# A change to a kernel

A Trainium2 kernel in raw Bass. Each change is traced through the code before it is run; then its result is given, and at the end why.

## The inputs

From the reference program:

~~~python
D_MODEL = 1024
BATCH = 1
SEQ = 256
DEPTH = 1
D_A = D_MODEL
K_A = 3
D_B = D_MODEL
K_B = 31
N_MEM = 256
N_HEADS = 4
HEAD_DIM = D_MODEL // N_HEADS
D_ATT = N_HEADS * HEAD_DIM
N_BRANCH = 3
D_FF = 2816
K_F = 3
EPS = 1e-6
IN_SPLITS = (3 * D_A, 3 * D_A + 2 * D_B, 3 * D_A + 2 * D_B + D_ATT)
D_IN = 3 * D_A + 2 * D_B + D_ATT + N_BRANCH * D_MODEL
DEPTH_2 = 2
GRID_W = 64
HEAD_DIM_2 = 64
Q_BLOCK = 128
ROPE_THETA = 10000.0
A_HEADS = 8
A_KV_HEADS = 2
B_HEADS = 8
B_Q_RANK = 384
B_KV_RANK = 256
B_NOPE = 64
B_ROPE = 32
B_V = 64
C_HEADS = 16
C_WIN_ROWS = 8
C_WIN_COLS = 16
D_FF_2 = 4 * D_MODEL
A_Q = A_HEADS * HEAD_DIM_2
A_KV = A_KV_HEADS * HEAD_DIM_2
EVEN_SPLITS = (A_Q, A_Q + A_KV, A_Q + 2 * A_KV, A_Q + 2 * A_KV + B_Q_RANK,
               A_Q + 2 * A_KV + B_Q_RANK + B_KV_RANK)
EVEN_IN = A_Q + 2 * A_KV + B_Q_RANK + B_KV_RANK + B_ROPE
MIX_WIDTH = A_HEADS * HEAD_DIM_2 + B_HEADS * B_V
C_WIDTH = C_HEADS * HEAD_DIM_2
N_EVEN = (DEPTH_2 + 1) // 2
def setup_inputs(seed=0):
    out = dict(first_inputs(seed))
    for name, value in second_inputs(seed + 1).items():
        if name != "x":
            out[name + "_2"] = value
    return out
def setup_inputs(seed=0):
    import zlib
    import numpy as np
    out = dict(_drawn_inputs(seed))
    spreads = {}
    factors = {'norm_mem_g': 8.0,
     'b_gate': 8.0,
     'conv_b_bias': 3.004,
     'ln_b_g': 6.469,
     'ln_b_b': 6.22,
     'norm_ffn_g': 3.825,
     'norm_mix_2': 3.0,
     'ev_a_q_norm_2': 8.0,
     'ev_a_k_norm_2': 8.0,
     'ev_b_q_norm_2': 8.0,
     'ev_b_kv_norm_2': 8.0,
     'od_rpb_2': 5.035}
    for name, (base, spread) in spreads.items():
        noise = np.random.default_rng([zlib.crc32(name.encode()), seed]).standard_normal(out[name].shape)
        drawn = base * np.exp(spread * noise) if base else spread * noise
        out[name] = __import__('jax').numpy.asarray(drawn.astype(out[name].dtype))
    for name, factor in factors.items():
        out[name] = (out[name] * factor).astype(out[name].dtype)
    return out
~~~

## The kernel

This version passes the check below. Parts that the changes do not touch are left out, as marked.

~~~python
from contextlib import ExitStack
import concourse.bass as bass
from concourse import mybir
F32 = mybir.dt.float32
F32R = mybir.dt.float32r
ACT = mybir.ActivationFunctionType
ALU = mybir.AluOpType
AX = mybir.AxisListType
P = 128
S = 256
T = S // P
D = 1024
# ... lines 13 to 16 left out
BW = 512
# ... lines 18 to 25 left out
MEM_HEADS, MEM_HD = 4, 256
A_HEADS, A_KV, B_HEADS, HD = 8, 2, 8, 64
B_NOPE, B_ROPE = 64, 32
B_QK = B_NOPE + B_ROPE
B_Q_RANK, B_KV_RANK = 384, 256
EV_IN = 1440
Z_K, Z_V, Z_CQ, Z_CKV, Z_KR = 512, 640, 768, 1152, 1408
C_HEADS = 16
GRID_W = 64
RPB_H, RPB_W = 15, 31
FAR = 1.0e30
V_CONVB, V_CONVA, V_MIX, V_MEM, V_GATE, V_CBIAS, V_LNG, V_LNB, V_FFN = 0, 31, 34, 35, 36, 39, 40, 41, 42
# ... lines 38 to 43 left out
G_QK = G_F2A + 2 * FP
G_V, G_ODO = G_QK + 8, G_QK + 12
# ... lines 46 to 50 left out
PHASES = [
# ... lines 52 to 58 left out
    ("qk", {0: 2, 1: 2, 2: 2, 3: 2}), ("v", HIGH4), ("att3", HEADS16), ("od_out", HIGH4),
# ... lines 60 to 75 left out
def two_blocks(nc, d, out):
    with ExitStack() as ctx:
# ... lines 78 to 89 left out
        o_up = sb("o_up", [P, 4 * S], F32R)
        o_low = sb("o_low", [P, 4 * S], F32R)
        kreg = sb("kreg", [P, 2048])
        vreg = sb("vreg", [P, 2048])
        qreg = sb("qreg", [P, 2048])
        gates = sb("gates", [P, 3 * KD * S])
        merged = sb("merged", [P, KD * S])
        UP = K_B - 1 + S
# ... lines 98 to 104 left out
        ps = ctx.enter_context(nc.psum_tensor("ps", [P, 8, BW], F32))
# ... lines 106 to 124 left out
        v_tok = vreg[:, :].rearrange("p (t n) -> p t n", t=T)
# ... lines 126 to 130 left out
        kvb = qreg[:, :].rearrange("p (t n) -> p t n", t=T)
# ... lines 132 to 138 left out
        dumped = (o_up, o_low)
# ... lines 140 to 142 left out
        rpb = misc[:, 0:16 * 219].rearrange("p (h n) -> p h n", h=C_HEADS)
        bias = gates[:, 0:16 * 384].rearrange("p (h j k) -> p h j k", h=C_HEADS, j=6)
        prob = work[:, 512:2048].rearrange("p (b t n) -> p b t n", b=3, t=T)
        UNIT_Q, UNIT_K, UNIT_V, UNIT = 0, 512, 1024, 1536
# ... lines 147 to 169 left out
        qk_hi, qk_lo, v_hi, v_lo, v_zero = sem("qk_hi"), sem("qk_lo"), sem("v_hi"), sem("v_lo"), sem("v_zero")
# ... lines 171 to 177 left out
        norm_sum, ln_dg, ln_bc = sem("norm_sum"), sem("ln_dg"), sem("ln_bc")
        h_sq, h_ss, h_ms, h_r, h_n = sem("h_sq"), sem("h_ss"), sem("h_ms"), sem("h_r"), sem("h_n")
        l_sq, l_ms, l_r, l_x, l_tr, l_hi = sem("l_sq"), sem("l_ms"), sem("l_r"), sem("l_x"), sem("l_tr"), sem("l_hi")
        rope_a, rope_b, ev_tr, bias_step = sem("rope_a"), sem("rope_b"), sem("ev_tr"), sem("bias_step")
        out_done = sem("out_done")
        block = ctx.enter_context(nc.Block())
        def heads_mem():
            units = [dict(q=(qreg[:, BW * h:BW * h + BW], P, BW), k=(kreg[:, BW * h:BW * h + BW], P, BW),
                          v=v_tok[:, :, h * MEM_HD:(h + 1) * MEM_HD], rows=(slice(0, P),),
                          chunks=(((0, 0), (S, S)),)) for h in range(MEM_HEADS)]
            return units
        def heads_even():
            both = (slice(0, HD), slice(HD, P))
            units = [dict(q=(qT_a[:, S * c:S * c + S], P, S), k=(kT_a, P, S),
                          v=z[:, :, Z_V:Z_V + P].rearrange("p t (h n) -> p t h n", h=2), rows=both,
                          chunks=(((0, 0),), ((0, 0),))) for c in range(A_HEADS // 2)]
            for unit in units[2:]:
                unit["same_keys"] = True
            rows = (slice(0, B_QK),) * 2
            units += [dict(q=(kreg[0:B_QK, BW * c:BW * c + BW], B_QK, BW), k=(vreg[0:B_QK, BW * c:BW * c + BW], B_QK, BW),
                           v=kvb.rearrange("p t (h n) -> p t h n", h=B_HEADS)[:, :, 2 * c:2 * c + 2, HD:P], rows=rows,
                           chunks=(((0, 0),), ((S, S),))) for c in range(B_HEADS // 2)]
# ... lines 200 to 208 stand in the diff
            "att3": (heads_odd(), 2, 12, 20, True, 2),
        }
        HEADS, PAIRS = 16, 8
        OUT = {"att2": G_EVO, "att3": G_ODO}
        O_BASE = {"att2": 4, "att3": 12}
        WEIGHTS_HI = {"att2": {7: G_EVO + 3, 11: G_F2A}, "att3": {1: G_ODO + 2, 7: G_ODO + 3, 11: G_F2B}}
        WEIGHTS_LO_POOL = {"att2": {0: G_EVO + 1, 4: G_EVO + 2}, "att3": {4: G_ODO + 2, 9: G_ODO + 3, 13: G_F2B}}
        WEIGHTS_LO_DVE = {"att2": {10: G_EVO + 3, 14: G_F2A}, "att3": {}}
        def shared_side(name, u):
            return name == "att2" and u in (2, 3)
        def values_ready(name, u):
            return {"att1": u + 1, "att2": 5 + u - (1 if u == 2 else 2 if u > 2 else 0), "att3": 11 + u}[name]
# ... lines 221 to 231 stand in the diff
                return part[:, UNIT_V:UNIT_V + T * 256].rearrange("p (t h n) -> p t h n", t=T, h=4)[:, :, 0:3:2, 0:HD]
            return qk, (unit["v"], v_place(hi_part), v_place(lo_part))
        @block.sync
        def _(sp):
            x_rows = d["x"].rearrange("(t p) n -> p t n", p=P)
            for t in range(T):
                sp.dma_start(x[:, t, :], x_rows[:, t, :]).then_inc(x_in[t], 16)
            def load(g, src, kk, i=0):
                n = src.shape[-1]
                if g >= R or not isinstance(i, int):
                    sp.wait_ge(lo_ready[g % R], g // R + i)
                sp.dma_start(raw[:, g % R, 0:kk * n].rearrange("p (k n) -> p k n", k=kk),
                             src).then_inc(raw_in[g % R], 16)
            def cols(w, c0):
                return d[w].rearrange("(k p) n -> p k n", p=P)[:, :, bass.ds(c0, 256)]
            def rows(w, k0, kk):
                return d[w].rearrange("(k p) n -> p k n", p=P)[:, bass.ds(k0, kk), :]
            for j, c0 in enumerate((3 * D, 4 * D, 5 * D)):
                load(G_UGQ + j, cols("w_in", c0), KD)
            with sp.Fori(1, 4) as i:
                for j, c0 in enumerate((3 * D, 4 * D, 5 * D)):
                    load(G_UGQ + j, cols("w_in", c0 + 256 * i), KD, i)
# ... lines 254 to 266 left out
            for i in range(4):
                load(G_WO + i, rows("w_o", 2 * i, 2), 2)
            load(G_FFN1, cols("w_up", 0), KD)
            load(G_FFN1 + 1, cols("w_up", D_FF), KD)
            with sp.Fori(0, FG - 1) as i:
                load(G_FFN1 + 2, cols("w_up", 256 * i + 256), KD, i)
                load(G_FFN1 + 3, cols("w_up", D_FF + 256 * i + 256), KD, i)
                load(G_FFN1 + 4, rows("w_down", 2 * i, 2), 2, i)
            load(G_EV - 1, rows("w_down", 2 * FG - 2, 2), 2)
            for i in range(8):
                load(G_EV + i, rows("ev_w_in", i, 1), 1)
            for i in range(3):
                load(G_UQ + i, rows("uq", i, 1), 1)
            load(G_UKV, rows("ukv", 0, 2), 2)
            for i in range(4):
                load(G_EVO + i, rows("ev_w_out", 2 * i, 2), 2)
            def ffn2(g0, up, down):
                load(g0, cols(up, 0), KD)
                with sp.Fori(0, (FP - 1) // 3) as i:
                    for j in range(3):
                        load(g0 + 1 + 2 * j, cols(up, 768 * i + 256 * (j + 1)), KD, 2 * i)
                        load(g0 + 2 + 2 * j, rows(down, 6 * i + 2 * j, 2), 2, 2 * i)
                load(g0 + 2 * FP - 1, rows(down, 2 * FP - 2, 2), 2)
# ... lines 290 to 295 left out
            for i in range(4):
                load(G_V + i, d["od_w_qkv"].rearrange("(k p) n -> p k n", p=P)[:, 2 * i:2 * i + 2, 2 * D:3 * D], 2)
            for i in range(4):
                load(G_ODO + i, rows("od_w_out", 2 * i, 2), 2)
# ... lines 300 to 306 left out
        def _(pool):
# ... lines 308 to 325 left out
            def lower(places):
                for src, up, low in places:
                    last = nc.gpsimd.tensor_tensor(out=low, in0=src, in1=up.bitcast(F32), op=ALU.subtract)
# ... lines 329 to 337 left out
            def lo(g, i=0):
                pool.wait_ge(hi_ready, g + 1 + R * i)
                nc.gpsimd.tensor_tensor(out=wlo[:, g % R, :], in0=raw[:, g % R, :], in1=whi[:, g % R, :].bitcast(F32),
                                        op=ALU.subtract).then_inc(lo_ready[g % R], 1)
            def attention(name):
                units, H, u0, n0, biased, k = ATT[name]
                for part, u in (("qk", 0), ("v", 0), ("qk", 1), ("qk", 2), ("v", 1), ("qk", 3), ("v", 2), ("v", 3)):
                    pool.wait_ge(qk_hi if part == "qk" else v_hi, u + 1)
                    qk, v = unit_parts(u, units[u], H)
                    if part == "qk":
                        lower(qk).then_inc(qk_lo, 1)
                    else:
                        lower([v]).then_inc(v_lo, 1)
                    if part == "qk" and u == 3:
# ... lines 352 to 354 left out
            def woven_heads(name):
                units, H, u0, n0, biased, k = ATT[name]
                def queries_keys(u):
                    pool.wait_ge(qk_hi, u0 + u + 1)
                    lower(unit_parts(u, units[u], H)[0]).then_inc(qk_lo, 1)
                def values(u):
# ... lines 361 to 364 left out
                    elif name == "att3":
                        for b in (4, 6):
                            pool.wait_ge(bank_read[b], USES["v"][b] + 1)
                    src, up, low = unit_parts(u, units[u], H)[1]
                    nc.gpsimd.tensor_copy(up, src).then_inc(v_hi, 1)
                    pool.wait_ge(v_hi, values_ready(name, u))
                    lower([(src, up, low)]).then_inc(v_lo, 1)
                pieces = []
                queries_keys(0)
                queries_keys(1)
                values(0)
                values(1)
                for i in range(HEADS):
# ... lines 378 to 384 left out
                    if i % 2 == 0 and u + 2 < PAIRS:
                        queries_keys(u + 2)
# ... lines 387 to 391 left out
            for c in CONV_POOL:
                pool.wait_ge(glu, 2 + c // 2)
                dst = conv[:, c * S:(c + 1) * S]
                for k in range(K_B):
                    src, w = misc[:, c * UP + k:c * UP + k + S], gain(V_CONVB + k, c)
                    if k == 0:
                        nc.gpsimd.tensor_scalar(dst, src, w, gain(V_CBIAS, c), ALU.mult, ALU.add).then_inc(pool_tap, 1)
                    else:
                        tap = work[:, S * (k % 2):S * (k % 2) + S]
                        nc.gpsimd.tensor_scalar(tap, src, w, None, ALU.mult).then_inc(pool_mul, 1)
# ... lines 402 to 427 left out
            for half in range(2):
                src = bass.AP(d["rpb_rev"].tensor, (5 - half) * RPB_W + 15 - 63,
                              [[1, GRID_W], [RPB_H * RPB_W, C_HEADS], [1, 219]])
                pool.dma_start(rpb[64 * half:64 * half + 64], src).then_inc(rpb_in, 16)
            pool.wait_ge(rpb_in, 32)
            steps = 0
            for h in range(C_HEADS):
# ... lines 435 to 448 left out
            woven_heads("att3")
# ... lines 450 to 452 left out
        def _(act):
            def hi(g, i=0):
                if isinstance(i, int):
                    g, i = g + R * i, 0
                    if g >= G_END:
                        return
                act.wait_ge(raw_in[g % R], 16 * (g // R + 1) + 16 * i)
                if g >= R:
                    act.wait_ge(slot_used, g - R + 1 + R * i)
                nc.scalar.activation(whi[:, g % R, :], raw[:, g % R, :], ACT.Copy).then_inc(hi_ready, 1)
            def squares(name, src, ready=None):
                n = NORMS.index(name)
                for b in range(2 * T):
# ... lines 466 to 469 left out
                    last = nc.scalar.activation(dumped[t][:, half], src[:, t, half], ACT.Square,
# ... lines 471 to 479 left out
            def square_of_rows(name, t, m, dump=None):
                c = T * NORMS.index(name) + t
                half = slice(BW * m, BW * m + BW)
                rows = dumped[t][:, half] if dump is None else dump[:, D * t + BW * m:D * t + BW * m + BW]
                last = nc.scalar.activation(rows, x[:, t, half], ACT.Square, accum_out=ss[:, c, m:m + 1])
# ... lines 485 to 498 left out
            def split_upper(unit_places):
                for src, upper, _lower in unit_places:
                    last = nc.scalar.activation(upper, src, ACT.Copy)
                return last
            def queries_keys(name, u):
                units, H, u0, n0, biased, k = ATT[name]
                if u >= 2:
                    act.wait_ge(at_s, n0 + H * (u - 1))
                split_upper(unit_parts(u, units[u], H)[0]).then_inc(qk_hi, 1)
            def values(name, u):
                units, H, u0, n0, biased, k = ATT[name]
                if u >= 2:
                    act.wait_ge(at_v, n0 + H * (u - 1))
                split_upper([unit_parts(u, units[u], H)[1]]).then_inc(v_hi, 1)
            def zeros_beside_values(parts):
                for part in parts:
                    gap = part[:, UNIT_V:UNIT_V + T * 256].rearrange("p (t n) -> p t n", t=T)[:, :, HD:P]
                    nc.scalar.activation(gap, ident[:, :].rearrange("p (t n) -> p t n", t=T), ACT.Copy,
                                         scale=0.0).then_inc(v_zero, 1)
# ... lines 518 to 525 left out
            def exponentials(name, i):
                units, H, u0, n0, biased, k = ATT[name]
                act.wait_ge(at_nm, n0 + i + 1)
                for t in range(T):
                    src = bsc[:, i % 2, t, :] if biased else bank(i % 2, t * S, t * S + S)
                    last = nc.scalar.activation(bank(i % 2, t * S, t * S + S), src, ACT.Exp,
                                                bias=att_nmax[:, 2 * (i % 2) + t:2 * (i % 2) + t + 1],
                                                scale=-1.0 if biased else 1.0,
                                                accum_out=att_sum[:, 16 * t + i:16 * t + i + 1])
                last.then_inc(at_e, 1)
            def attention(name):
                units, H, u0, n0, biased, k = ATT[name]
                N = len(units)
                for i in range(N + 3):
                    n = n0 + i
                    if i < N:
                        exponentials(name, i)
                    if 2 <= i < N + 2:
                        act.wait_ge(at_t, n - 1)
                        if i >= 4:
                            act.wait_ge(at_v, n - 3)
                        nc.scalar.activation(unit_hi[i % 2][:, PT], bank(2 + i % 2), ACT.Copy).then_inc(at_h, 1)
                    if i == 1:
                        queries_keys(name, 3)
                    if i >= 4 and i - 2 < N:
                        values(name, i - 2)
                act.wait_ge(at_v, n0 + N)
                for b in range(4):
                    nc.scalar.activation(p_hi[:, BW * b:BW * (b + 1)], bank(4 + b), ACT.Copy).then_inc(o_hi, 1)
            def woven_heads(name, late=None):
                units, H, u0, n0, biased, k = ATT[name]
                def output_upper(u):
                    act.wait_ge(at_v, n0 + 2 * u + 2)
                    if u >= 4:
                        act.wait_ge(slot_used, OUT[name] + (u - 4) // 2 + 1)
                    nc.scalar.activation(o_up[:, S * u:S * u + S] if u < 4 else o_up[:, S * (u - 4):S * (u - 4) + S],
                                         bank(3, 0, S), ACT.Copy).then_inc(o_hi, 1)
# ... lines 563 to 577 stand in the diff
                        if i - at in (0, 2):
                            hi_half(g, (i - at) // 2)
                    if i + 2 < HEADS:
                        exponentials(name, i + 2)
                output_upper(PAIRS - 1)
                hi(OUT[name] + 5)
            act.dma_start(vec_rows, d["vecs"]).then_inc(vec_in, 16)
            act.dma_start(mem_rows, d["mem"].rearrange("(t p) n -> p t n", p=P)).then_inc(mem_in, 16)
            squares("n_mix", x, lambda b: act.wait_ge(x_in[b // 2], 16))
            act.wait_ge(vec_tr, 1)
            nc.scalar.activation(vec[:, :], bank(0, 0, KD * NV), ACT.Copy).then_inc(bank_read[0], 1)
            act.wait_ge(bank_read[0], 1)
            norm_upper("n_mix", p_hi)
            hi(0)
            hi(1)
            hi(2)
            squares("n_mem", mem_rows, lambda b: act.wait_ge(mem_in, 16))
            U = USES["ugq"]
            with act.Fori(0, 4) as i:
                hi(G_UGQ + 3, i)
                act.wait_ge(slot_used, G_UGQ + 2 + 3 * i)
                act.wait_ge(glu, i + 1)
# ... lines 600 to 602 left out
                nc.scalar.activation(qreg[:, bass.ds(BW * i, BW)], bank(2), ACT.Copy,
# ... lines 604 to 608 left out
            for i in range(4):
                act.wait_ge(slot_used, G_KV + i + 1)
                nc.scalar.activation(kreg[:, BW * i:BW * (i + 1)], bank(i % 3), ACT.Copy).then_inc(bank_read[i % 3], 1)
                hi(G_KV + i + 3)
            for i in range(4):
                if i == 3:
                    act.wait_ge(slot_used, G_KV + 8)
                    for b in range(4):
                        nc.scalar.activation(v_tok[:, b // 2, BW * (b % 2):BW * (b % 2) + BW], bank(3 + b),
# ... lines 618 to 638 left out
            queries_keys("att1", 0)
# ... lines 640 to 643 left out
            queries_keys("att1", 1)
            queries_keys("att1", 2)
# ... lines 646 to 755 left out
            for i in range(11):
# ... lines 757 to 762 left out
                else:
                    reg = kreg if i < 7 else vreg
                    dst = reg[0:B_QK, BW * ((i - 3) % 4):BW * ((i - 3) % 4) + BW]
                src = ps[0:B_QK, b, :] if i > 2 else bank(b, 0, n)
                by = HD ** -0.5 if i < 2 else B_QK ** -0.5 if 2 < i < 7 else 1.0
                nc.scalar.activation(dst, src, ACT.Copy, scale=by).then_inc(bank_read[b], 1)
                if i == 2:
# ... lines 770 to 772 left out
                    queries_keys("att2", 0)
                    queries_keys("att2", 1)
            woven_heads("att2")
            after_residual("ev_out", 4, "n_ffn2a", "n_ffn2a", kreg)
            hi(G_EVO + 6)
            def group(k, n, slot, up, i=0):
                act.wait_ge(slot_used, up + 1 + 6 * i)
                if FP * k + n > 0:
                    act.wait_ge(f2_sq, FP * k + n + 3 * i)
                nc.scalar.activation(work[:, 0:BW], bank(slot), ACT.Relu).then_inc(f2_r, 1)
                hi(up + 3, 2 * i)
                act.wait_ge(f2_sq, FP * k + n + 1 + 3 * i)
                nc.scalar.activation(q_hi[:, BW * slot:BW * slot + BW], work[:, 1024:1536], ACT.Copy).then_inc(f2_hi, 1)
            def ffn2(k, g0):
                group(k, 0, 0, g0)
                def three(i):
                    for j in range(3):
                        group(k, 1 + j, (1 + j) % 3, g0 + 1 + 2 * j, i)
                        hi(g0 + 5 + 2 * j, 2 * i)
                with act.Fori(0, (FP - 1) // 3 - 1) as i:
                    three(i)
                three((FP - 1) // 3 - 1)
            ffn2(0, G_F2A)
            after_residual("ffn2a", 4, "n_mix2b", "n_mix2b")
            hi(G_QK + 2)
            rows_of_roots("rb_qk", 4)
            for i in range(8):
                hi(G_QK + i + 3)
            zeros_beside_values((q_hi, q_lo))
# ... lines 802 to 815 stand in the diff
                zeros_beside_values((p_hi, p_lo))
                for b in range(4, 8):
                    act.wait_ge(bank_read[b], USES["v"][b] + 1)
            woven_heads("att3", after_values)
            after_residual("od_out", 4, "n_ffn2b", "n_ffn2b", kreg)
            hi(G_ODO + 6)
            ffn2(1, G_F2B)
            after_residual("ffn2b", 4, "fin2", None)
        @block.vector
        def _(dve):
            def lo(g, i=0):
                if isinstance(i, int):
                    g, i = g + R * i, 0
                    if g >= G_END:
                        return
                dve.wait_ge(hi_ready, g + 1 + R * i)
                nc.vector.tensor_tensor(wlo[:, g % R, :], raw[:, g % R, :], whi[:, g % R, :].bitcast(F32),
                                        ALU.subtract).then_inc(lo_ready[g % R], 1)
            def mean_square(n, t):
                c = T * n + t
                dve.wait_ge(norm_sq, c + 1)
                nc.vector.tensor_tensor(sm[:, c:c + 1], ss[:, c, 0:1], ss[:, c, 1:2], ALU.add).then_inc(norm_sum, 1)
# ... lines 838 to 840 left out
            def normalise(name, src, with_stats=True):
# ... lines 842 to 845 left out
                for t in range(T):
                    dve.wait_ge(norm_r, T * POW_NORMS.index(name) + t + 1)
                    nc.vector.tensor_scalar(xn[:, t, :], src[:, t, :], rr[:, T * n + t:T * n + t + 1], None,
                                            ALU.mult).then_inc(norm_xn, 1)
            def norm_lower(name, hi_part, lo_part):
                m = TNORMS.index(name)
                for c in range(KD):
                    dve.wait_ge(norm_hi, KD * m + c // 2 * 2 + 2)
                    nc.vector.scalar_tensor_tensor(
                        out=lo_part[:, c * S:(c + 1) * S], in0=bank(c // 2, c % 2 * S, c % 2 * S + S),
                        scalar=gain(TGAIN[m], c), in1=hi_part[:, c * S:(c + 1) * S].bitcast(F32),
                        op0=ALU.mult, op1=ALU.subtract).then_inc(bank_read[c // 2] if c % 2 else norm_lo, 1)
            def residual(k, b0, g_next, squared_root=None):
                for n, (t, m) in enumerate(RESIDUAL_ORDER):
# ... lines 860 to 863 left out
                    rows, b = x[:, t, BW * m:BW * m + BW], b0 + t + 2 * m
                    if squared_root is None:
                        nc.vector.tensor_tensor(rows, rows, bank(b), ALU.add).then_inc(bank_read[b], 1)
                    else:
                        c = T * NORMS.index(squared_root) + t
                        nc.vector.scalar_tensor_tensor(out=rows, in0=bank(b), scalar=rr[:, c:c + 1], in1=rows,
# ... lines 870 to 885 left out
            def maxima(name, i):
                units, H, u0, n0, biased, k = ATT[name]
                dve.wait_ge(at_s, n0 + i + 1)
                both = ps[:, i % 2, :].rearrange("p (t n) -> p t n", t=T)
                pair = slice(2 * (i % 2), 2 * (i % 2) + 2)
                if biased:
                    for t in range(T):
                        last = nc.vector.tensor_tensor_reduce(
                            out=bsc[:, i % 2, t, :], in0=both[:, t, :],
# ... lines 895 to 898 left out
                else:
                    nc.vector.tensor_reduce(out=att_nmax[:, pair], in_=both, axis=AX.X, op=ALU.max,
# ... lines 901 to 912 left out
            def rows_lower(name, i, b):
                dve.wait_ge(at_h, ATT[name][3] + i + 1)
                nc.vector.tensor_tensor(unit_lo[i % 2][:, PT], bank(b), unit_hi[i % 2][:, PT].bitcast(F32),
                                        ALU.subtract).then_inc(bank_read[b], 1)
            def attention(name):
                N = len(ATT[name][0])
                for i in range(N + 3):
# ... lines 920 to 923 left out
                    if i >= 3:
                        rows_lower(name, i - 3, 2 + (i - 3) % 2)
                    layer_norm_scales(i)
                for b in range(4):
                    dve.wait_ge(o_hi, b + 1)
                    nc.vector.tensor_tensor(p_lo[:, BW * b:BW * (b + 1)], bank(4 + b),
                                            p_hi[:, BW * b:BW * (b + 1)].bitcast(F32),
                                            ALU.subtract).then_inc(bank_read[4 + b], 1)
            def lo_half(g, n):
                if n == 0:
                    dve.wait_ge(hi_ready, g + 1)
                part = slice(1024 * n, 1024 * n + 1024)
                last = nc.vector.tensor_tensor(wlo[:, g % R, part], raw[:, g % R, part],
                                               whi[:, g % R, part].bitcast(F32), ALU.subtract)
                if n:
                    last.then_inc(lo_ready[g % R], 1)
            def woven_heads(name):
                def output_lower(u):
                    at = slice(S * (u % 4), S * (u % 4) + S)
                    dve.wait_ge(o_hi, O_BASE[name] + u + 1)
                    nc.vector.tensor_tensor(o_low[:, at], bank(3, 0, S), o_up[:, at].bitcast(F32),
                                            ALU.subtract).then_inc(bank_read[3], 1)
                if name == "att3":
                    dve.wait_ge(bias_step, 5 * C_HEADS)
                maxima(name, 0)
                divided(name, 0)
                maxima(name, 1)
# ... lines 951 to 959 stand in the diff
                        if i - at in (0, 1):
                            lo_half(g, i - at)
                output_lower(PAIRS - 1)
            dve.wait_ge(bank_read[0], 1)
            by_row = vec.rearrange("p (c n) -> p n c", n=NV)
            nc.vector.tensor_tensor(by_row[:, V_FIN, :], by_row[:, V_FIN, :], by_row[:, V_MIX2, :],
                                    ALU.mult).then_inc(vec_fin, 1)
            normalise("n_mix", x)
            norm_lower("n_mix", p_hi, p_lo)
            lo(0)
            lo(1)
            lo(2)
            acc = [bank(7, 0, S), bank(7, S, 2 * S)]
            TAPS = K_B + 1
            def conv_part(n, part):
                c, base = CONV_DVE[n], TAPS * n
                if part == 0:
                    dve.wait_ge(glu, 2 + c // 2)
                for k in (range(0, 8), range(8, 16), range(16, 24), range(24, K_B))[part]:
                    src, w = misc[:, c * UP + k:c * UP + k + S], gain(V_CONVB + k, c)
                    if k < 2:
                        if base and k == 0:
                            dve.wait_ge(conv_tap, base)
                        nc.vector.tensor_scalar(acc[k], src, w, None, ALU.mult).then_inc(conv_tap, 1)
                    else:
                        dve.wait_ge(conv_tap, base + k - 1)
                        dst = conv[:, c * S:(c + 1) * S] if k == K_B - 2 else acc[k % 2]
                        nc.vector.scalar_tensor_tensor(out=dst, in0=src, scalar=w, in1=acc[k % 2],
# ... lines 988 to 993 left out
            def ugq(i, parts=()):
# ... lines 995 to 1001 left out
                for n, part in parts[:1]:
                    conv_part(n, part)
                lo(G_UGQ + 5, i)
                for n, part in parts[1:]:
# ... lines 1006 to 1017 left out
            def branch_a(i):
# ... lines 1019 to 1025 left out
                for m in range(2 * K_A):
                    b, k = m % 2, K_A - 1 - m // 2
                    src = gcv[:, b, k:k + S]
                    w = vec[:, bass.ds(2 * NV * i + b * NV + V_CONVA + k, 1)]
                    dst = ca[:, b * S:(b + 1) * S]
                    if m < 2:
                        nc.vector.tensor_scalar(dst, src, w, None, ALU.mult).then_inc(ca_step, 1)
                    else:
                        dve.wait_ge(ca_step, 2 * K_A * i + m)
                        nc.vector.scalar_tensor_tensor(out=dst, in0=src, scalar=w, in1=dst, op0=ALU.mult,
# ... lines 1036 to 1303 left out
                def three(i, last=False):
                    for j in range(3):
                        group(k, 1 + j, (1 + j) % 3, g0 + 1 + 2 * j, i)
                        if not (last and j == 2):
                            lo(g0 + 5 + 2 * j, 2 * i)
                with dve.Fori(0, (FP - 1) // 3 - 1) as i:
                    three(i)
                three((FP - 1) // 3 - 1, True)
            ffn2(0, G_F2A)
            dve.wait_ge(f2_rr, 1)
            residual(3, 4, G_QK, "n_ffn2a")
            norm_lower("n_mix2b", p_hi, p_lo)
            mean_squares("n_mix2b")
            roots_beside("n_mix2b")
            lo(G_QK + 2)
            dve.wait_ge(bank_read[4], USES["rb_qk"][4] + 1)
            beside = rb.unsqueeze(1).to_broadcast([P, 2, S])
            for i in range(8):
                dve.wait_ge(slot_used, G_QK + i + 1)
                reg = qreg if i < 4 else kreg
                nc.vector.scalar_tensor_tensor(
                    out=reg[:, BW * (i % 4):BW * (i % 4) + BW].rearrange("p (h n) -> p h n", h=2),
                    in0=ps[:, i % 4, :].rearrange("p (h n) -> p h n", h=2), scalar=-(HD ** -0.5) if i < 4 else 1.0,
                    in1=beside, op0=ALU.mult, op1=ALU.mult).then_inc(bank_read[i % 4], 1)
                lo(G_QK + i + 3)
            for i in range(3):
                lo(G_V + i + 3)
            woven_heads("att3")
            residual(4, 4, G_ODO + 4)
            norm_lower("n_ffn2b", p_hi, p_lo)
            squared_roots("n_ffn2b")
            lo(G_ODO + 6)
            ffn2(1, G_F2B)
            dve.wait_ge(f2_rr, 2)
            residual(5, 4, G_END, "n_ffn2b")
            mean_squares("fin2")
            final_norm("fin2", 1)
        @block.tensor
        def _(pe):
            def three_passes(dst, w_at, x_at, weights_first, first, last):
                (wh, wl), (xh, xl) = w_at, x_at
                for n, (w, a) in enumerate(((wh, xh), (wh, xl), (wl, xh))):
                    lhs, rhs = (w, a) if weights_first else (a, w)
                    ins = nc.tensor.matmul(dst, lhs, rhs, start=first and n == 0, stop=last and n == 2)
                return ins
            def to_channels(g, b, pair, i=0, after=None, low=0):
                pe.wait_ge(lo_ready[g % R], g // R + 1 + i)
                r = g % R
                for h in range(2):
                    for k in range(KD):
                        if after and h == 0:
# ... lines 1355 to 1360 left out
                        at = slice(256 * k + P * h, 256 * k + P * h + P)
                        ins = three_passes(bank(b, S * h, S * h + S), (whi[:, r, at], wlo[:, r, at]),
                                           [a[:, S * k:S * k + S] for a in pair], True, k == 0, k == KD - 1)
                ins.then_inc(slot_used, 1)
            def to_residual(g, pair, k0, b0, first, last, i=0):
                pe.wait_ge(lo_ready[g % R], g // R + 1 + i)
                r = g % R
                for t, m in RESIDUAL_ORDER:
                    for k in range(2):
                        at, c0 = S * (k0 + k) + P * t, D * k + BW * m
                        ins = three_passes(bank(b0 + t + 2 * m), (whi[:, r, c0:c0 + BW], wlo[:, r, c0:c0 + BW]),
                                           [a[:, at:at + P] for a in pair], False, first and k == 0, last and k == 1)
# ... lines 1373 to 1375 left out
            def to_rows(g, tiles, pair, k0, b0, nb, n, first, last, i=0):
                pe.wait_ge(lo_ready[g % R], g // R + 1 + i)
                r = g % R
                for t in range(T):
                    for k in range(tiles):
                        at = S * (k0 + k) + P * t
                        for m in range(nb):
                            c0 = k * nb * n + m * n
                            ins = three_passes(bank(b0 + nb * t + m, 0, n), (whi[:, r, c0:c0 + n], wlo[:, r, c0:c0 + n]),
                                               [a[:, at:at + P] for a in pair], False,
# ... lines 1386 to 1410 left out
                        if c % 2:
                            last.then_inc(norm_tr, 1)
            def rows_of_roots(phase, n, b):
                free(b, USES[phase][b])
                pe.wait_ge(rb_dg, n)
                for t in range(T):
                    last = nc.tensor.matmul(bank(b, P * t, P * t + P), mean_w[:, :], rb_diag[:, P * t:P * t + P],
                                            start=True, stop=True)
                last.then_inc(rb_mm, 1)
            def ready_low(phase):
                for b in range(4):
                    free(b, USES[phase][b] + 1)
            def parts_product(dst, left, right, first, last):
                (lh, ll), (rh, rl) = left, right
                for n, (a, b) in enumerate(((lh, rh), (lh, rl), (ll, rh))):
                    ins = nc.tensor.matmul(dst, a, b, start=first and n == 0, stop=last and n == 2)
                return ins
            def scores(name, i):
                units, H, u0, n0, biased, k = ATT[name]
                u, h = i // H, i % H
                pe.wait_ge(qk_lo, u0 + u + 1)
                if i < 2:
# ... lines 1433 to 1443 stand in the diff
            def rows_transposed(name, i, b, uses):
                n = ATT[name][3] + i
                free(b, uses)
                pe.wait_ge(at_p, n + 1)
                for m in range(2):
                    for t in range(T):
                        ins = nc.tensor.transpose(bank(b, S * m + P * t, S * m + P * t + P),
                                                  prob[:, i % 3, t, P * m:P * m + P], ident[:, :])
                ins.then_inc(at_t, 1)
            def attention(name):
                units, H, u0, n0, biased, k = ATT[name]
                N = len(units)
                for i in range(2, N + 4):
                    if i < N:
                        scores(name, i)
                    if i < N + 2:
                        rows_transposed(name, i - 2, 2 + i % 2, USES[name][2 + i % 2] + (i - 2) // 2)
                    if i >= 4:
                        u, b = i - 4, 2 + i % 2
                        if i == 4:
                            for high in range(4, 8):
                                free(high, USES[name][high])
                        pe.wait_ge(v_lo, values_ready(name, u))
                        free(b, USES[name][b] + u // 2 + 1)
                        if u == MEM_HEADS - 1:
                            pe.wait_ge(ln_ms, 1)
                        for j in range(2):
                            at = S * (2 * u + j)
                            for m in range(2):
                                v0, p0 = UNIT_V + S * m + P * j, UNIT + S * m
                                ins = parts_product(
                                    bank(4 + at // BW, at % BW, at % BW + S),
                                    [a[:, v0:v0 + P] for a in unit_sides(u, H)],
                                    [a[u % 2][:, p0:p0 + S] for a in (unit_hi, unit_lo)], m == 0, m == 1)
                        ins.then_inc(at_v, 1)
                    if i == 2:
                        pe.wait_ge(ln_sq, 1)
                        for t in range(T):
                            for c in range(KD):
                                last = nc.tensor.matmul(bank(7, t, t + 1), ln_sqs[:, S * c + P * t:S * c + P * t + P],
                                                        mean_w[:, 0:1], start=c == 0, stop=c == KD - 1)
                        last.then_inc(ln_var, 1)
            def woven_heads(name):
# ... lines 1487 to 1494 stand in the diff
                    for m in range(2):
                        v0, p0 = UNIT_V + S * m + HD * h, UNIT + S * m
                        ins = parts_product(bank(3, 0, S), [a[:, v0:v0 + P] for a in unit_sides(u, H)],
                                            [a[i % 2][:, p0:p0 + S] for a in (unit_hi, unit_lo)],
                                            h == 0 and m == 0, h == 1 and m == 1)
                    ins.then_inc(at_v, 1)
                def half_of_output(u, half):
                    g = OUT[name] + u // 2
                    r, at0 = g % R, D * (u % 2)
                    if u == 0 and half == 0:
                        for b in range(4, 8):
                            free(b, USES["ev_out" if name == "att2" else "od_out"][b])
                    if half == 0:
                        pe.wait_ge(lo_ready[r], g // R + 1)
                        free(3, USES[name][3] + u + 1)
                    for t, m in RESIDUAL_ORDER[2 * half:2 * half + 2]:
                        rows, c0 = S * (u % 4) + P * t, at0 + BW * m
                        ins = three_passes(bank(4 + t + 2 * m), (whi[:, r, c0:c0 + BW], wlo[:, r, c0:c0 + BW]),
                                           [a[:, rows:rows + P] for a in (o_up, o_low)], False, u == 0, u == PAIRS - 1)
                        if u == PAIRS - 1 and (t, m) != RESIDUAL_ORDER[3]:
                            ins.then_inc(rows_done, 1)
                    if half and u % 2:
# ... lines 1517 to 1621 left out
            for i in range(KD):
# ... lines 1623 to 1628 left out
                for t in range(T):
                    for m in range(3):
                        if i == 0:
                            free(EV_BANKS[t][m], USES["ev_in"][EV_BANKS[t][m]])
                        at, c0 = S * i + P * t, 480 * m
                        ins = three_passes(bank(EV_BANKS[t][m], 0, 480), (whi[:, r, c0:c0 + 480], wlo[:, r, c0:c0 + 480]),
                                           [a[:, at:at + P] for a in p_pair], False, i == 0, i == KD - 1)
# ... lines 1636 to 1652 left out
            for i in range(11):
# ... lines 1654 to 1657 left out
                for c in range(1 if i == 2 else 2):
                    for t in range(T):
                        at = slice(S * c + P * t, S * c + P * t + P)
                        if i < 2:
                            src = qrot[:, t, P * (2 * i + c):P * (2 * i + c) + P]
                        elif i == 2:
                            src = z[:, t, Z_K:Z_V]
                        else:
                            h = 2 * ((i - 3) % 4) + c
                            src = (qb if i < 7 else kf)[:, t, B_QK * h:B_QK * h + B_QK]
                        dst = ps[:, b, at] if i < 3 else ps[0:B_QK, b, at]
                        last = nc.tensor.transpose(dst, src, ident[:, :])
# ... lines 1670 to 1694 left out
            for i in range(8):
                free(i % 4, USES["qk"][i % 4] + i // 4)
# ... lines 1697 to 1701 left out
            for i in range(4):
                if i == 3:
                    scores("att3", 0)
                    scores("att3", 1)
                to_rows(G_V + i, 2, p_pair, 2 * i, 4, 2, BW, i == 0, i == 3)
            woven_heads("att3")
            transpose_sum("n_ffn2b", "od_out", 4)
            ffn2("ffn2b", 1, G_F2B, "n_ffn2b")
def rope_table():
# ... lines 1711 to 1713 left out
    parts = []
    for width in (HD // 2, B_ROPE // 2):
# ... lines 1716 to 1718 left out
        parts += [cos[0], cos[0], cos[1], cos[1], -sin[0], sin[0], -sin[1], sin[1]]
    return np.ascontiguousarray(np.concatenate(parts, axis=1).astype(np.float32))
def kernel(**inputs):
# ... lines 1722 to 1725 left out
    rows = [a["conv_b_w"][0], a["conv_a_w"][0], a["norm_mix_g"], a["norm_mem_g"], a["b_gate"].reshape(3, D),
# ... lines 1727 to 1732 left out
    data = {
        "x": a["x"][0], "mem": a["mem"][0], "vecs": np.concatenate(rows, axis=0),
# ... lines 1735 to 1752 left out
~~~

## The check

Each version is built for the chip and then run in the instruction-level simulator with its race detector on. The run must end, and the outputs must be finite and agree with the reference within bounds. A version can fail by a data race, a semaphore race, a deadlock, NaN or inf, wrong values, a read of memory that it has not written, or a refusal by the build. The simulator fills memory that was never written with NaN and refuses most reads of bytes that still belong to an earlier tile. The race detector takes semaphore waits and drains, with what follows from them, as order. Queue order serves between TensorE's matmuls and transposes, except in the row-tile case below; on another engine it does not order a compute instruction's write after an earlier compute instruction's read, whatever the distance. It also counts as data races, when nothing orders them, two engines on one PSUM bank and 32-partition quadrant, reads included; two matmuls from different row tiles of one tiling mode into one bank and quadrant; and two Pool instructions in which different Q7 cores both read or both write the same 16 partitions, the cores being counted from each operand's start partition. A wait on an engine's compute instruction covers its earlier compute instructions. Most reads of SBUF or PSUM bytes last written under another tensor's name are refused, padding included.

## Change 1, to the kernel above

~~~diff
--- before.py
+++ after.py
@@ -200,9 +200,11 @@
             return units
         def heads_odd():
             both = (slice(0, HD), slice(HD, P))
-            return [dict(q=(qreg[:, S * c:S * c + S], P, S), k=(kreg[:, S * c:S * c + S], P, S),
-                         v=v_tok[:, :, P * c:P * c + P].rearrange("p t (h n) -> p t h n", h=2), rows=both,
-                         chunks=(((0, 0),), ((0, 0),))) for c in range(C_HEADS // 2)]
+            units = [dict(q=(qreg[:, S * c:S * c + S], P, S), k=(kreg[:, S * c:S * c + S], P, S),
+                          v=v_tok[:, :, P * c:P * c + P].rearrange("p t (h n) -> p t h n", h=2), rows=both,
+                          chunks=(((0, 0),), ((0, 0),))) for c in range(C_HEADS // 2)]
+            units[1]["beside_outputs"] = True
+            return units
         ATT = {
             "att1": (heads_mem(), 1, 0, 0, False, 0),
             "att2": (heads_even(), 2, 4, 4, False, 1),
@@ -221,11 +223,16 @@
         def unit_sides(u, H):
             side = (u + 2 - H) % 2
             return unit_hi[side], unit_lo[side]
+        def scores_sides(u, unit, H):
+            if "beside_outputs" in unit:
+                return (o_up, o_low), 2 * S, 3 * S
+            return unit_sides(u, H), UNIT_Q, UNIT_K
         def unit_parts(u, unit, H):
+            (hi_part, lo_part), q_at, k_at = scores_sides(u, unit, H)
+            qk = []
+            for at, (src, rows, n) in ((q_at, unit["q"]), (k_at, unit["k"]))[:1 if "same_keys" in unit else 2]:
+                qk.append((src, hi_part[0:rows, at:at + n], lo_part[0:rows, at:at + n]))
             hi_part, lo_part = unit_sides(u, H)
-            qk = []
-            for at, (src, rows, n) in ((UNIT_Q, unit["q"]), (UNIT_K, unit["k"]))[:1 if "same_keys" in unit else 2]:
-                qk.append((src, hi_part[0:rows, at:at + n], lo_part[0:rows, at:at + n]))
             def v_place(part):
                 if H == 1:
                     return part[:, UNIT_V:UNIT_V + T * S].rearrange("p (t n) -> p t n", t=T)
@@ -563,15 +570,16 @@
                 exponentials(name, 0)
                 if late:
                     late()
-                exponentials(name, 1)
+                else:
+                    exponentials(name, 1)
                 for i in range(HEADS):
                     n, u = n0 + i, i // 2
+                    if i % 2 == 0 and u:
+                        output_upper(u - 1)
                     act.wait_ge(at_t, n + 1)
                     if i >= 2:
                         act.wait_ge(at_v, n - 1)
                     nc.scalar.activation(unit_hi[i % 2][:, PT], bank(2), ACT.Copy).then_inc(at_h, 1)
-                    if i % 2 == 0 and u:
-                        output_upper(u - 1)
                     if i % 2 == 0 and u + 2 < PAIRS:
                         queries_keys(name, u + 2)
                     for at, g in WEIGHTS_HI[name].items():
@@ -802,14 +810,17 @@
             for b in range(4):
                 act.wait_ge(bank_read[b], USES["qk"][b] + 2)
             queries_keys("att3", 0)
-            for i in range(3):
-                hi(G_V + i + 3)
+            hi(G_V + 3)
+            queries_keys("att3", 1)
+            hi(G_V + 4)
             def after_values():
+                hi(G_V + 5)
                 act.wait_ge(slot_used, G_V + 4)
-                queries_keys("att3", 1)
                 r0 = T * NORMS.index("n_mix2b")
                 act.wait_ge(norm_r, T * POW_NORMS.index("n_mix2b") + T)
                 for b in (0, 2, 1, 3):
+                    if b == 1:
+                        exponentials("att3", 1)
                     nc.scalar.activation(v_tok[:, b // 2, BW * (b % 2):BW * (b % 2) + BW], bank(4 + b),
                                          ACT.Copy, scale=rr[:, r0 + b // 2:r0 + b // 2 + 1])\
                         .then_inc(bank_read[4 + b], 1)
@@ -951,9 +962,9 @@
                 for i in range(HEADS):
                     if i + 1 < HEADS:
                         divided(name, i + 1)
-                    rows_lower(name, i, 2)
                     if i % 2 == 0 and i:
                         output_lower(i // 2 - 1)
+                    rows_lower(name, i, 2)
                     if i + 2 < HEADS:
                         maxima(name, i + 2)
                     for at, g in WEIGHTS_LO_DVE[name].items():
@@ -1433,11 +1444,11 @@
                     free(i, USES[name][i])
                 else:
                     pe.wait_ge(at_p, n0 + i - 1)
-                parts = unit_sides(u, H)
+                parts, q_at, k_at = scores_sides(u, units[u], H)
                 rows, chunks = units[u]["rows"][h], units[u]["chunks"][h]
                 for t in range(T):
                     for j, (q0, k0) in enumerate(chunks):
-                        q0, k0 = UNIT_Q + q0 + P * t, UNIT_K + k0
+                        q0, k0 = q_at + q0 + P * t, k_at + k0
                         ins = parts_product(bank(i % 2, S * t, S * t + S), [a[rows, q0:q0 + P] for a in parts],
                                             [a[rows, k0:k0 + S] for a in parts], j == 0, j == len(chunks) - 1)
                 ins.then_inc(at_s, 1)
@@ -1487,8 +1498,8 @@
                 units, H, u0, n0, biased, k = ATT[name]
                 def head_times_values(i):
                     u, h = i // 2, i % 2
-                    if i == 0:
-                        pe.wait_ge(v_zero, 4 * k)
+                    if i in (0, 2):
+                        pe.wait_ge(v_zero, 4 * k - 2 + i)
                     pe.wait_ge(v_lo, values_ready(name, u))
                     free(2, USES[name][2] + i + 1)
                     free(3, USES[name][3] + u)
~~~

### Trace

1. The hunks, in order.
 - `heads_odd`: unit 1 of att3 gains the key `beside_outputs`.
 - `scores_sides`/`unit_parts`: unit 1's queries and keys go to `o_up`/`o_low` at columns 2S=512 and 3S=768. Its values stay in `unit_sides`.
 - ACT `woven_heads`: with `late`, `exponentials(name, 1)` moves into the callback. `output_upper(u - 1)` moves ahead of the copy of bank 2.
 - ACT before att3: `hi(G_V+3)`, `queries_keys("att3", 1)`, `hi(G_V+4)`. `hi(G_V+5)` moves into `after_values`, which also issues `exponentials("att3", 1)` before the copy of bank 5.
 - DVE `woven_heads`: `output_lower` now precedes `rows_lower`.
 - PE `scores`: offsets come from `scores_sides`.
 - PE `head_times_values`: waits on `v_zero` for i=0 and i=2.

2. Unit 1's new place, sizes and operands. `o_up` and `o_low` are `[P, 4 * S]` F32R, 1024 columns. Queries take 512:768 and keys 768:1024, with rows=P, so all fits. `lower` reads `up.bitcast(F32)` on Pool from SBUF, and no PSUM is involved. PE reads `a[rows, q0:q0 + P]` with q0 = 512 or 640 and keys 768:1024, in partitions 0:64 or 64:128, as before. Legal and in bounds.

3. Is the content of `o_up` free when `queries_keys("att3", 1)` writes it? Before that, these tensors held att2 outputs (read by PE) and squares dumped by ACT (`dumped = (o_up, o_low)`). Before these copies ACT waits `bank_read[b] >= USES["qk"][b] + 2` for b=0..3. Those increments come from DVE after `slot_used >= G_QK + i + 1`, which PE raises well after att2's output product. So the PE reads are ordered. Pool's write of `o_low` follows `pool.wait_ge(qk_hi, 12+1+1)`, an ACT increment later than ACT's dumps. The sources `qreg` and `kreg` for unit 1 are complete by the same wait, since eight results over four banks give 2 per bank. Closed.

4. Who overwrites it? `output_upper(2)` writes `o_up[:, 512:768]`, now at i=6, after `act.wait_ge(at_v, 20 + 6)`. That increment is on PE's head 5, later in PE's queue than scores of heads 2 and 3, whose `at_s` the softmax chain had already needed. `output_upper(3)` writes 768:1024 at i=8 after `at_v` 28. DVE's `output_lower(2)` follows `o_hi`, so it is later still. Pool's reads of `o_up` precede `qk_lo`, on which PE waited. Closed.

5. Unit 3 still goes to side 1 (p_hi/p_lo). `queries_keys(name, 3)` waits `at_s >= 20 + 4`. Scores of heads 2 and 3 follow the last `to_rows(G_V + 3, ...)` in PE's order, so `p_pair` is no longer read. Closed.

6. The zeros. Each of att3's two `zeros_beside_values` calls covers two parts, giving 2 increments. For att3 k=2, the call on (q_hi, q_lo) brings the count to 6 and the one on (p_hi, p_lo) to 8. PE waits `4*2-2+0 = 6` at i=0 and 8 at i=2. All increments are ACT's. Unit 0 is on side 0 (q) and unit 1 on side 1 (p), so these match. For att2 the waits are 2 and 4; lines 770 to 772 and others are left out, so the order of its increments is not checked.

7. The swap of `output_upper` and the bank 2 copy. At i=2, `output_upper(0)` waits `at_v >= n0+2`, that is, head 1's values product. That product needs `at_h` of head 1 and `bank_read[2]` from `rows_lower(1)`, both issued in trip 1. DVE's `output_lower(0)` at i=2 waits for `o_hi`, raised by that copy, and `rows_lower(2)` comes after. Neither engine needs head 2's copy first, so no cycle shows here. PE's loop, partly left out, is not checked further.

8. Now the moved `hi(G_V+5)`. In the old code ACT issued `hi(G_V+3)`, `hi(G_V+4)` and `hi(G_V+5)` before `woven_heads("att3", after_values)`. Now its order is:
 - `hi(G_V + 3)`, raising `hi_ready` to G_V+4
 - `queries_keys("att3", 1)`
 - `hi(G_V + 4)`, raising `hi_ready` to G_V+5
 - `exponentials(name, 0)` in `woven_heads`
 - `late()`, whose first line is `hi(G_V + 5)`, raising `hi_ready` to G_V+6.
 The count before agrees: the loop `hi(G_QK + i + 3)` ends at G_QK+10 = G_V+2, since `G_V = G_QK + 8`, so `hi_ready` was G_V+3.

9. What does `exponentials("att3", 0)` need? `act.wait_ge(at_nm, n0 + i + 1)` with n0=20 asks for 21. Att1 has 4 heads and att2 has 16, so 20 have been counted. The 21st belongs to `maxima("att3", 0)` on DVE, which makes the negated maximum that this exponential takes as its bias.

10. Where is `maxima("att3", 0)` in DVE's order? The DVE block, untouched by the diff, reads
 `for i in range(3): lo(G_V + i + 3)` and then `woven_heads("att3")`.
 With i=2, `lo(G_V + 5)` executes `dve.wait_ge(hi_ready, G_V + 6)`. Does an early return skip it? `if g >= G_END` does not hold: G_V+5 = G_ODO+1, and later groups G_ODO+2, G_ODO+3 and G_F2B are still loaded. So the wait is real.

11. Can anything else bring `hi_ready` to G_V+6? It counts weight groups made by ACT in order. The next ones, in `WEIGHTS_HI["att3"]` and after, lie later in ACT's queue. The cycle is therefore:
 - DVE stands at `hi_ready >= G_V+6`, ahead of `maxima("att3", 0)`.
 - ACT stands at `at_nm >= 21`, ahead of `hi(G_V + 5)`.
 ScalarE and VectorE queues are strict FIFO by the Trainium skill's PSUM page, so neither skips its wait. PE's scores 0 and 1 do not help, because DVE never reaches the instruction that consumes them. The depth R does not matter.

12. The other moved call, `exponentials("att3", 1)` before bank 5's copy, needs `at_nm` 22 from `maxima(name, 1)`. On DVE that follows `maxima(name, 0)` and `divided(name, 0)`, which needs only head 0's exponentials. It would close if step 11 did not stop the run first.

13. Weighing. The storage move to `o_up`/`o_low` holds by steps 3 to 5, and the zeros' counts fit for att3. The cycle of step 11 depends on no timing: before att3's first exponential, DVE waits for a weight group that ACT makes only after it. The expected first failure is a deadlock at the start of att3.

Verdict before the run: it deadlocks (chance of passing: 3 in 100).

### Result

The version deadlocked.

~~~text
DeadlockException: Deadlock detected!
simulate(): machine quiescent with 18 timeline(s) still parked — deadlock:
  Core 0: ACT waits for DVE, DVE waits for ACT.
  The program has branches, so an instruction said to be still to come may never run.
  Core 0: ACT is stuck at I-2375 (Activation, kernel.py:538): at_nm (Sem154) is 20 and must be >= 21. DVE I-9748 (ISA, kernel.py:904) would add 1, but comes 5 instructions after I-4117, where DVE is stuck; 15 more instructions would add to it.
  Core 0: DVE is stuck at I-4117 (TensorTensor, kernel.py:843): hi_ready (Sem1
~~~

## Trying a fix

Steps 8 to 11 found this: ACT's wait, `at_nm` 20 against 21, is step 9's; DVE's `hi_ready` wait is step 10's, its numbers cut off. `hi(G_V + 5)` must precede the first exponential; PE's `to_rows(G_V + 2)` precedes `scores("att3", 0)` anyway.

~~~diff
--- before.py
+++ after.py
@@ -814,6 +814,6 @@
             queries_keys("att3", 1)
             hi(G_V + 4)
+            hi(G_V + 5)
             def after_values():
-                hi(G_V + 5)
                 act.wait_ge(slot_used, G_V + 4)
                 r0 = T * NORMS.index("n_mix2b")
~~~

`hi_ready` reaches G_V+6 before ACT waits for `at_nm` 21, so DVE passes `lo(G_V + 5)` and reaches `maxima("att3", 0)`. The kernel before the change made this group before the first exponential too. What remains is att3's new order: unit 1 in `o_up`/`o_low`, the second exponential among the copies, and the swapped output steps. Their waits appear closed, although PE's woven loop is partly left out. Chance of passing: 88 in 100.

The patched version passed the check.

The run confirms that the wait cycle was the fault; the patched version was not run on a chip. The patch cures it and gives up one part of the change: `hi(G_V + 5)` again stands before att3's first exponential. The run tested the rest of the change together; no run tested its parts one by one. That `to_rows(G_V + 2)` is the use on which `hi(G_V + 5)` waits takes R as 3, and the line defining R is left out. "`hi(G_V + 5)` must precede the first exponential" holds only while DVE's loop stands: its last `lo` could instead follow `maxima("att3", 0)`.

## Why change 1 failed

The rule is that a queue does not pass its own blocked wait, so a producer moved behind a wait is lost to a consumer that stands ahead of what ends that wait. The Trainium skill's PSUM page calls the ScalarE and VectorE queues strict FIFO. A chip would therefore hang too (not run).

Before the change, all three `hi` calls preceded the first exponential, so the same DVE loop was safe.

The trace in hindsight. The forecast was right, and steps 8 to 11 decided it. The recount agrees: 4 + 16 heads give 20, G_V + 5 is G_ODO + 1, and `hi_ready` stood at G_V + 3 before the changed lines.

Steps 5 and 6 placed units on the p or q side, though the lines defining `unit_hi` and `unit_lo` are left out. Step 3 also leaned on unprinted att2 lines, and steps 6 and 7 stated their gaps. Step 12 rests on `divided`, whose lines are left out. Step 10's "untouched by the diff" fits only the lines that it quotes, since the diff reorders DVE's `woven_heads`. The patched version differs from the failing one in the place of ACT's `hi(G_V + 5)` alone, and it passed. That settles in the simulator the doubts about the move to `o_up`/`o_low`, the `v_zero` counts and the swapped copies, taken together.

To carry over. When a producer call is moved behind a wait on one engine's queue, find every consumer of its semaphore on the other engines. Check whether such a consumer stands ahead, directly or through further waits, of an instruction that the wait needs.
